# A change to a kernel

A Trainium2 kernel in raw Bass. Each change is traced through the code before it is run; then its result is given, and at the end why.

## The inputs

From the reference program:

~~~python
D_MODEL = 1024
BATCH = 1
SEQ = 256
DEPTH = 1
D_INNER = D_MODEL
M_WIDTH = D_INNER // 2
M_HEADS = 4
M_HEAD_DIM = M_WIDTH // M_HEADS
H_WIDTH = D_INNER - M_WIDTH
H_GROUPS = 8
HYENA_ORDER = 2
N_DIR = 2
CHUNK = 128
FILTER_EMB = 33
FILTER_HIDDEN = 64
N_SIN = 3
DECAY_TARGET = 1e-2
FAST_DECAY_PCT = 0.3
SLOW_DECAY_PCT = 1.5
D_FF = 4 * D_MODEL
N_GATE = 2 * N_DIR * M_HEADS
EPS = 1e-6
OFF_MQ = 0
OFF_MK = OFF_MQ + M_WIDTH
OFF_HV = OFF_MK + M_WIDTH
OFF_HX1 = OFF_HV + H_WIDTH
OFF_HX2 = OFF_HX1 + H_WIDTH
N_CONV = OFF_HX2 + H_WIDTH
OFF_MV = N_CONV
OFF_MO = OFF_MV + M_WIDTH
OFF_GATE = OFF_MO + M_WIDTH
N_IN = OFF_GATE + N_GATE
MIX_WIDTH = D_MODEL
ATTN_WIDTH = MIX_WIDTH // 2
POOL_WIDTH = MIX_WIDTH - ATTN_WIDTH
N_HEADS = 8
HEAD_DIM = ATTN_WIDTH // N_HEADS
DILATED_BRANCHES = ((128, 1), (512, 4), (2048, 16))
MAX_SPAN = 2048
Q_BLOCK = 128
POOL_WINDOWS = (2, 4, 8, 16)
POOL_GROUP = POOL_WIDTH // len(POOL_WINDOWS)
PEER_HEADS = 8
PEER_NKEYS = 128
N_MOD = 6
def setup_inputs(seed=0):
    out = dict(first_inputs(seed))
    for name, value in second_inputs(seed + 1).items():
        if name != "x":
            out[name + "_2"] = value
    return out
def setup_inputs(seed=0):
    import zlib
    import numpy as np
    out = dict(_drawn_inputs(seed))
    spreads = {}
    factors = {'b_ada_2': 7.25, 'norm1_g_2': 7.321, 'pool_scale_2': 5.168, 'norm2_g_2': 4.818}
    for name, (base, spread) in spreads.items():
        noise = np.random.default_rng([zlib.crc32(name.encode()), seed]).standard_normal(out[name].shape)
        drawn = base * np.exp(spread * noise) if base else spread * noise
        out[name] = __import__('jax').numpy.asarray(drawn.astype(out[name].dtype))
    for name, factor in factors.items():
        out[name] = (out[name] * factor).astype(out[name].dtype)
    return out
~~~

## The kernel

This version passes the check below. Parts that the changes do not touch are left out, as marked.

~~~python
import math
from contextlib import ExitStack
import numpy as np
import concourse.bass as bass
import concourse.mybir as mybir
P = 128
T = 256
TT = T // P
D = 1024
DC = D // P
FF = 4 * D
HALF = 512
HC = HALF // P
M_HEADS = 4
FILTER_EMB, FILTER_HIDDEN = 33, 64
A_HEADS, A_DIM = 8, 64
HEAD_ORDER = (0, 2, 4, 6, 1, 3, 5, 7)
BRANCHES = ((128, 1), (512, 4), (2048, 16))
WINDOWS = (2, 4, 8, 16)
PAD = 16
PEER_HEADS, NKEYS, TOPK = 8, 128, 16
SLOTS = PEER_HEADS * TOPK
N_MOD = 6
EPS = 1e-6
NEG = -1e30
LOWEST = -3.0e38
BESIDE = 48
GROUP = 4
RING = 4
TILE = D
F32 = mybir.dt.float32
F32R = mybir.dt.float32r
U32 = mybir.dt.uint32
ALU = mybir.AluOpType
ACT = mybir.ActivationFunctionType
AX = mybir.AxisListType
STREAM = {}
_at = 0
for _name, _n in (("conv", 20), ("ogate", 4), ("value", 4), ("out", 8), ("mlp_in", 32), ("mlp_out", 32),
                  ("qk", 8), ("pool_in", 4), ("value2", 4), ("out2", 8), ("peer_q", 16)):
    STREAM[_name] = _at
    _at += _n
N_TILES = _at
COLS = {}
_at = 0
for _name, _n in (("norm_mix_pre", DC), ("norm_mix_post", DC), ("norm_mlp_pre", DC), ("norm_mlp_post", DC),
                  ("tap0", 20), ("tap1", 20), ("tap2", 20), ("conv_b", 20), ("mlstm_norm", HC),
                  ("hyena_norm", HC), ("norm1", DC), ("pool_scale", HC), ("norm2", DC), ("final", DC),
                  ("b_ada", N_MOD * DC), ("c", DC), ("b_gates", 1), ("filt_b", 3), ("filt_freq", 3)):
    COLS[_name] = _at
    _at += _n
N_COLS = _at
CONST = {}
# ... lines 54 to 57 left out
N_CONST = _at
# ... lines 59 to 66 left out
COUNT_AT = A_HEADS * P + A_HEADS * T
ATT_COLS = COUNT_AT + HC * T
class Queue:
    def __init__(self, engine, sem):
        self.engine, self.sem, self.n, self.i, self.per = engine, sem, 32, None, 0
        engine.sem_inc(sem, self.n)
    def after(self, *steps):
        for sem, value in steps:
            self.engine.wait_ge(sem, value)
    def mark(self, instruction):
        instruction.then_inc(self.sem, 1)
        self.n += 1
        return (self.sem, self.n if self.i is None else self.n + self.i * self.per)
    def enter(self, i, per):
        self.i, self.per, self.first = i, per, self.n
    def again(self, i):
        self.i, self.n = i, self.first
    def leave(self, trips):
        assert self.n == self.first + self.per, (self.n - self.first, self.per)
        self.n = self.first + trips * self.per
        self.i = None
        return (self.sem, self.n)
    def before(self, nth):
        assert self.first + nth > self.per
        return (self.sem, self.i * self.per + (self.first + nth - self.per))
    def last(self):
        return (self.sem, self.n)
    def last_at(self, back=0):
        return (self.sem, self.i * self.per + (self.n + back))
def build(nc, x_d, tiles_d, u_d, v_d, ada_d, cols_d, const_d, const1_d, att_d, gate_w_d, f1_d, f23_d, f4_d,
          fbias_d, poolw_d, keys_d, out_d):
    ctx = ExitStack()
    with ctx:
        def sem(name):
            return ctx.enter_context(nc.semaphore(name))
        def sb(name, shape, stack=ctx, dt=F32):
            return stack.enter_context(nc.sbuf_tensor(name, [P, *shape], dt))
        PE = Queue(nc.tensor, sem("pe_steps"))
        VE = Queue(nc.vector, sem("vector_steps"))
        SE = Queue(nc.scalar, sem("scalar_steps"))
        GP = Queue(nc.gpsimd, sem("gpsimd_steps"))
        banks = [ctx.enter_context(nc.psum_tensor(f"bank{n}", [P, 512], F32)) for n in range(8)]
        freed = {}
        def free(*numbers):
            PE.after(*(freed[b] for b in numbers if b in freed))
        ring = sb("ring", [RING, TILE])
        cols = sb("cols", [N_COLS])
        const = sb("const", [N_CONST])
        xT = sb("xT", [DC, T])
        h_hi, h_lo = sb("h_hi", [DC, T], dt=F32R), sb("h_lo", [DC, T], dt=F32R)
        w_hi, w_lo = sb("w_hi", [2, TILE], dt=F32R), sb("w_lo", [2, TILE], dt=F32R)
        rstd = sb("rstd", [T])
        mod = sb("mod", [N_MOD * DC])
        gain = sb("gain", [DC])
        def col(name, c=0, n=1, rows=P):
            return cols[0:rows, COLS[name] + c:COLS[name] + c + n]
        def col_at(name, c):
            return cols[:, bass.ds(c + COLS[name], 1)]
        def cst(name, n, rows=P):
            return const[0:rows, CONST[name]:CONST[name] + n]
        ident, ones = cst("ident", P), cst("ones", P)
        ones_half, iota = cst("ones_half", P), cst("iota", P)
        eps_col = cst("eps", 1)
        def load(engine, name, out, in_):
            s = sem("loaded_" + name)
            engine.dma_start(out, in_).then_inc(s, 16)
            return (s, 16)
        tile_loaded = [sem(f"tile_loaded{k}") for k in range(RING)]
        half_used = sem("half_used")
        nc.tensor.sem_inc(half_used, 2 * RING)
        def fetch(k, j, source):
            nc.sync.wait_ge(half_used, 2 * j + 2)
            nc.sync.dma_start(ring[:, k, :], source.rearrange("a p n -> p (a n)")).then_inc(tile_loaded[k], 16)
        def arrived(k, j):
            return (tile_loaded[k], (j - k) * (16 // RING) + 16)
        def used(j, half=1):
            return (half_used, j * 2 + (half + 1 + 2 * RING))
        half_rounded, half_split = sem("half_rounded"), sem("half_split")
        whole = [0]
        def split(k, j, beside=None):
            nc.scalar.wait_ge(*arrived(k, j))
            rest = None
            if beside is not None:
                nc.scalar.wait_ge(*used(j - 2))
                rest = beside()
            for half in range(2):
                at = slice(half * HALF, (half + 1) * HALF)
                nc.scalar.wait_ge(*used(j - 2, half))
                nc.scalar.copy(w_hi[:, k % 2, at], ring[:, k, at]).then_inc(half_rounded, 1)
                nc.vector.wait_ge(half_rounded, (j - whole[0]) * 2 + (half + 1))
                if half == 0 and rest is not None:
                    rest()
                nc.vector.tensor_tensor(w_lo[:, k % 2, at], ring[:, k, at], w_hi[:, k % 2, at],
                                        ALU.subtract).then_inc(half_split, 1)
        def parts_of(j, half):
            return (half_split, (j - whole[0]) * 2 + (half + 1))
        def add_parts(out, weight, moving, start, stop):
            nc.tensor.matmul(out, weight[0], moving[0], start=start, stop=False)
            nc.tensor.matmul(out, weight[0], moving[1], start=False, stop=False)
            return nc.tensor.matmul(out, weight[1], moving[0], start=False, stop=stop)
        def product3(out, k, j, rhs, first=True, last=True):
            for half in range(2):
                PE.after(parts_of(j, half))
                for c in range(half * DC // 2, (half + 1) * DC // 2):
                    at = slice(c * P, (c + 1) * P)
                    mm = add_parts(out, (w_hi[:, k % 2, at], w_lo[:, k % 2, at]), rhs(c), first and c == 0,
                                   last and c == DC - 1)
                mm.then_inc(half_used, 1)
        def block(k, c):
            return ring[:, k, c * P:(c + 1) * P]
        def product(out, k, j, rhs, first=True, last=True):
            PE.after(arrived(k, j))
            for c in range(DC):
                mm = nc.tensor.matmul(out, block(k, c), rhs(c), start=first and c == 0, stop=last and c == DC - 1)
                if c % (DC // 2) == DC // 2 - 1:
                    mm.then_inc(half_used, 1)
        def h_parts(c):
            return h_hi[:, c, :], h_lo[:, c, :]
        def into_parts(src, at, ready):
            SE.after(*ready)
            s = SE.mark(nc.scalar.copy(h_hi[:, at:at + 2, :], src))
            VE.after(s)
            return VE.mark(nc.vector.tensor_tensor(h_lo[:, at:at + 2, :], src, h_hi[:, at:at + 2, :],
                                                   ALU.subtract))
        def linear(name, n, evict, queues, begin=None, last=False):
            trips = n // RING
            base = STREAM[name]
            free(*range(RING))
            def trip(i, follow=True):
                if begin is not None:
                    begin(i)
                for k in range(RING):
                    j = base + i * RING + k
                    fetch(k, j, tiles_d[bass.ds(j, 1)])
                for k in range(RING):
                    j = base + i * RING + k
                    q, nth = evict.frees[k]
                    PE.after(q.before(nth))
                    if follow or k < RING - 1:
                        split((k + 1) % RING, j + 1)
                    product3(banks[k][:, 0:T], k, j, h_parts)
                    evict(k, i * RING + k, banks[k][:, 0:T], used(j))
            with nc.Fori(0, trips - last) as i:
                for q, per in queues:
                    q.enter(i, per)
                trip(i)
            if last:
                for q, per in queues:
                    q.again(trips - 1)
                trip(trips - 1, False)
            steps = [q.leave(trips) for q, _ in queues]
            for k in range(RING):
                freed[k] = evict.frees[k][0].last()
            return steps
        def values(name, v_sb):
            base = STREAM[name]
# ... lines 223 to 238 left out
            return freed[t]
        def inverse_rms(src, sq, n_chunks, width, bank, ready, selector=None):
            SE.after(*ready)
            half = n_chunks // 2
# ... lines 243 to 256 left out
            return VE.mark(nc.vector.reciprocal(rstd[:, :], rstd[:, :]))
        def normalise(dst, src, gains, ready, shift=None):
            VE.after(*ready)
            for c in range(DC):
                s = VE.mark(nc.vector.scalar_tensor_tensor(dst[:, c, :], src[:, c, :], gains(c), rstd[:, :],
                                                           ALU.mult, ALU.mult))
            if shift is not None:
                VE.after(s)
                for c in range(DC):
                    s = VE.mark(nc.vector.tensor_scalar(dst[:, c, :], dst[:, c, :], shift(c), None, ALU.add))
            return s
        def normalise_into_parts(tmp, src, gains, ready, shift=None):
            VE.after(*ready)
            s = rounded = None
            for c in range(0, DC, 2):
                for n in (c, c + 1):
                    s = VE.mark(nc.vector.scalar_tensor_tensor(tmp[:, n, :], src[:, n, :], gains(n), rstd[:, :],
                                                               ALU.mult, ALU.mult))
                if shift is not None:
                    VE.after(s)
                    for n in (c, c + 1):
                        s = VE.mark(nc.vector.tensor_scalar(tmp[:, n, :], tmp[:, n, :], shift(n), None, ALU.add))
                SE.after(s)
                done, rounded = rounded, SE.mark(nc.scalar.copy(h_hi[:, c:c + 2, :], tmp[:, c:c + 2, :]))
                for step, at in ((done, c - 2), (rounded, c) if c == DC - 2 else (None, 0)):
                    if step:
                        VE.after(step)
                        s = VE.mark(nc.vector.tensor_tensor(h_lo[:, at:at + 2, :], tmp[:, at:at + 2, :],
                                                            h_hi[:, at:at + 2, :], ALU.subtract))
            return s
        loaded_cols = load(nc.scalar, "cols", cols[:, :], cols_d)
        loaded_x = load(nc.scalar, "x", xT[:, :, :], x_d)
        loaded_const = load(nc.scalar, "const", const[:, :], const_d)
        for q in (PE, VE, SE, GP):
            q.after(loaded_cols, loaded_const)
        SE.after(loaded_x)
        VE.after(loaded_x)
        with ExitStack() as one:
            c1 = sb("const1", [N_CONST1], one)
            cv = sb("cv", [20, T], one)
            v_sb = sb("v_sb", [TT, HALF], one)
            og = sb("og", [HC, T], one)
            mixT = sb("mixT", [DC, T], one)
            gate_w = sb("gate_w", [DC, 16], one)
            gates = sb("gates", [T], one)
            f1 = sb("f1", [FILTER_HIDDEN], one)
            f23 = sb("f23", [2, FILTER_HIDDEN], one)
            hid = sb("hid", [T], one)
            turns = sb("turns", [T], one)
# ... lines 306 to 308 left out
            f4 = ks[:, :, :, :].rearrange("p a b n -> p (a b n)")
            loaded_c1 = load(nc.scalar, "const1", c1[:, :], const1_d)
            loaded_f1 = load(nc.scalar, "filt_w1", f1[0:FILTER_EMB, :], f1_d)
            loaded_f23 = load(nc.scalar, "filt_w23", f23[0:FILTER_HIDDEN, :, :], f23_d)
            loaded_f4 = load(nc.scalar, "filt_w4", f4[0:FILTER_HIDDEN, :], f4_d)
            loaded_gw = load(nc.scalar, "gate_w", gate_w[:, :, :], gate_w_d)
            for q in (PE, VE):
                q.after(loaded_c1)
            PE.after(loaded_f1, loaded_f23, loaded_f4, loaded_gw)
            def c1v(name, n, rows=P):
                return c1[0:rows, CONST1[name]:CONST1[name] + n]
# ... lines 320 to 332 left out
            def filter_layer(n, lhsT, rhs, ready):
                H = FILTER_HIDDEN
# ... lines 335 to 366 left out
                def __call__(self, k, chunk, psum, done):
                    dst = cv[:, bass.ds(chunk, 1), :]
                    SE.after(done)
                    s = SE.mark(nc.scalar.activation(dst, psum.unsqueeze(1), ACT.Identity,
                                                     bias=col_at("conv_b", chunk), scale=col_at("tap1", chunk)))
                    VE.after(s)
                    right, left = dst[:, :, 1:T], dst[:, :, 0:T - 1]
                    s = VE.mark(nc.vector.scalar_tensor_tensor(right, psum[:, 0:T - 1].unsqueeze(1),
                                                               col_at("tap0", chunk), right, ALU.mult, ALU.add))
                    VE.after(s)
                    return VE.mark(nc.vector.scalar_tensor_tensor(left, psum[:, 1:T].unsqueeze(1),
                                                                  col_at("tap2", chunk), left, ALU.mult, ALU.add))
# ... lines 379 to 396 left out
            def row(name):
                return rows[name][0:M_HEADS, :, :]
# ... lines 399 to 406 left out
            def bank_row(b):
                return banks[b][0:M_HEADS, :].rearrange("p (d t) -> p d t", d=2)
# ... lines 409 to 420 left out
            def along(name, d):
                return rows[name][0:M_HEADS, 0, :] if d == 0 else rows[name][0:M_HEADS, 1, ::-1]
# ... lines 423 to 451 left out
            for order in range(2):
                for d, dst in ((0, kf), (1, kb)):
                    for t in range(TT):
# ... lines 455 to 460 left out
                        s = freed[b] = VE.mark(nc.vector.tensor_tensor(dst[:, order, t, :], banks[b][:, :],
                                                                       window[:, t, :], ALU.mult))
            nc.gpsimd.wait_ge(*s)
            nc.gpsimd.dma_start(kb[0:1, :, 0, :], fbias_d).then_inc(fbias_s, 16)
            VE.after((fbias_s, 16))
            s1 = VE.mark(nc.vector.tensor_tensor(ks[:, :, :, :], kf[:, :, :, :], kb[:, :, :, :], ALU.add))
# ... lines 467 to 472 left out
            def spectrum(dst, matrix, src, b):
                free(b)
                for t in range(TT):
                    mm = nc.tensor.matmul(banks[b][:, :], matrix(t), src(t), start=t == 0, stop=t == TT - 1)
                mm = PE.mark(mm)
                SE.after(mm)
                freed[b] = SE.mark(nc.scalar.copy(dst, banks[b][:, :]))
                return freed[b]
# ... lines 481 to 534 left out
            def mlstm_head(h):
                scores, peaks, negms, den = banks[4], banks[5], banks[6], banks[7]
                PE.after(qk_ready, rows_ready)
                free(4, 5, 6, 7)
                for t in range(TT):
                    mm = nc.tensor.matmul(scores[:, t * T:(t + 1) * T], cv[:, 16 + h, t * P:(t + 1) * P],
                                          cv[:, 12 + h, :], start=True, stop=True)
                sel = c1v("head_rows", M_HEADS * P, M_HEADS)[:, h * P:(h + 1) * P]
                nc.tensor.matmul(peaks[:, :], sel, rows["peak"][0:M_HEADS, :, :], start=True, stop=True)
                mm = PE.mark(nc.tensor.matmul(negms[:, :], sel, rows["negm"][0:M_HEADS, :, :], start=True,
                                              stop=True))
                VE.after(mm, ccol_ready)
                SE.after(mm)
                for t in range(TT):
                    s = freed[5] = VE.mark(nc.vector.tensor_tensor(k_tok[:, t, :], peaks[:, :], dir_mask[:, t, :],
                                                                   ALU.add))
                    SE.after(s)
                    for d in range(2):
                        at = (d * TT + t) * M_HEADS + h
                        e = SE.mark(nc.scalar.activation(k_tok[:, t, d * T:(d + 1) * T],
                                                         k_tok[:, t, d * T:(d + 1) * T], ACT.Exp,
                                                         bias=ccol[:, at:at + 1]))
                    VE.after(e)
                    s = VE.mark(nc.vector.scalar_tensor_tensor(
                        k_tok[:, t, :].rearrange("p (d n) -> p d n", d=2),
                        scores[:, t * T:(t + 1) * T].unsqueeze(1).to_broadcast([P, 2, T]), float(P) ** -0.5,
                        k_tok[:, t, :].rearrange("p (d n) -> p d n", d=2), ALU.mult, ALU.mult))
                g = freed[6] = SE.mark(nc.scalar.activation(guard[:, :], negms[:, :], ACT.Exp))
                PE.after(s)
                for t in range(TT):
                    mm = nc.tensor.matmul(den[:, :], ones, k_tok[:, t, :], start=t == 0, stop=t == TT - 1)
                summed = PE.mark(mm)
                for t in range(TT):
                    mm = nc.tensor.matmul(scores[:, :], v_sb[:, t, h * P:(h + 1) * P], k_tok[:, t, :],
                                          start=t == 0, stop=t == TT - 1)
                nums = PE.mark(mm)
                VE.after(summed, g)
                s = VE.mark(nc.vector.scalar_tensor_tensor(parts[:, :], den[:, :], -1.0, guard[:, :], ALU.mult,
                                                           ALU.max))
                VE.after(s)
                s = VE.mark(nc.vector.tensor_tensor(parts[:, :], den[:, :], parts[:, :], ALU.max))
                VE.after(s)
                freed[7] = s
                s = VE.mark(nc.vector.reciprocal(parts[:, :], parts[:, :]))
                VE.after(s, nums)
                s = freed[4] = VE.mark(nc.vector.tensor_tensor(parts[:, :], scores[:, :], parts[:, :], ALU.mult))
                VE.after(s)
                out = VE.mark(nc.vector.tensor_tensor(hm[:, h, :], parts[:, 0:T], parts[:, T:2 * T], ALU.add))
                return out
# ... lines 584 to 601 left out
            zT = scratch[:, 4:8, :]
            for c in range(HC):
                dst = banks[c][:, 0:T]
                free(c)
                for n, (mat, y) in enumerate(((inv_cos, yr), (inv_sin, yi))):
                    for f in range(TT):
                        mm = nc.tensor.matmul(dst, y[:, f, c * P:(c + 1) * P], mat[:, f, :], start=n + f == 0,
                                              stop=n + f == TT)
                mm = PE.mark(mm)
                VE.after(mm)
                z_ready = freed[c] = VE.mark(nc.vector.tensor_tensor(zT[:, c, :], dst, cv[:, 8 + c, :], ALU.mult))
            mlstm_head(3)
            VE.after(VE.last(), og_ready)
            hm_ready = VE.mark(nc.vector.tensor_tensor(hm[:, :, :], hm[:, :, :], og[:, :, :], ALU.mult))
            sq4 = scratch[:, 0:4, :]
            def group_norm(src, sums, n_group, dst, gain_name, ready, before):
                SE.after(*ready, *before)
                s = SE.mark(nc.scalar.activation(sq4, src, ACT.Square))
                PE.after(s)
                free(0, 1)
                for c in range(HC):
                    mm = nc.tensor.matmul(banks[c // 2][:, (c % 2) * T:(c % 2 + 1) * T], sums, sq4[:, c, :],
                                          start=True, stop=True)
                mm = PE.mark(mm)
                SE.after(mm)
                for b in range(2):
                    s = freed[b] = SE.mark(nc.scalar.activation(sq4[:, 2 * b:2 * b + 2, :],
                                                     banks[b][:, :].rearrange("p (a n) -> p a n", a=2), ACT.Sqrt,
                                                     bias=eps_col, scale=1.0 / n_group))
                VE.after(s)
                s = VE.mark(nc.vector.reciprocal(sq4, sq4))
# ... lines 633 to 636 left out
                return s
            s = group_norm(zT, ones_half, HALF // 8, lambda c: mixT[:, HC + c, :], "hyena_norm", [z_ready], [])
            for c in (0, 2):
                into_parts(mixT[:, HC + c:HC + c + 2, :], HC + c, [s])
# ... lines 641 to 646 left out
            class Copy:
                frees = [(SE, k + 1) for k in range(RING)]
                def __init__(self, dst):
                    self.dst = dst
                def __call__(self, k, chunk, psum, done):
                    SE.after(done)
                    return SE.mark(nc.scalar.copy(self.dst[:, bass.ds(chunk, 1), :], psum.unsqueeze(1)))
            def residual(y, gains, normed):
                s = normalise(y, y, gains, [normed])
                VE.after(s)
                return VE.mark(nc.vector.tensor_tensor(xT[:, :, :], xT[:, :, :], y[:, :, :], ALU.add))
            (y_ready,) = linear("out", DC, Copy(yT), [(SE, RING)])
            normed = inverse_rms(yT, scratch, DC, D, 4, [y_ready])
            x_ready = residual(yT, lambda c: col("norm_mix_post", c), normed)
            normed = inverse_rms(xT, scratch, DC, D, 4, [x_ready])
            h_ready = normalise_into_parts(scratch, xT, lambda c: col("norm_mlp_pre", c), [normed])
            PE.after(h_ready)
            mix_done = h_ready
        with ExitStack() as two:
            ff_hi, ff_lo = (sb(n, [FF // P, T], two, F32R) for n in ("ff_hi", "ff_lo"))
            yT = sb("yT2", [DC, T], two)
            scratch = sb("scratch2", [DC, T], two)
            NQ = N_MOD * D // 4
            ada_w = [sb(f"ada_w{b}", [NQ], two) for b in range(2)]
            acc = sb("acc", [N_MOD * D], two)
            sc = sb("silu_c", [DC], two)
            ada_loaded = [sem(f"ada_loaded{b}") for b in range(2)]
            SE.after(mix_done)
            VE.after(SE.mark(nc.scalar.activation(sc[:, :], col("c", 0, DC), ACT.Silu)))
            VE.after(VE.mark(nc.vector.memset(acc[:, :], 0.0)))
            GP.after(VE.last())
            def ada_load(half, i):
                for b in range(2):
                    q = 2 * half + b
                    nc.gpsimd.wait_ge(*VE.before(b + 1))
                    nc.gpsimd.dma_start(ada_w[b][:, :], ada_d[bass.ds(i, 1), :, q * NQ:(q + 1) * NQ]
                                        .rearrange("a p n -> p (a n)")).then_inc(ada_loaded[b], 16)
            def ada_add(half, i, b):
                q = 2 * half + b
                VE.after((ada_loaded[b], i * 16 + 16 + half * DC * 16))
                dst = acc[:, q * NQ:(q + 1) * NQ]
                VE.mark(nc.vector.scalar_tensor_tensor(dst, ada_w[b][:, :], sc[:, bass.ds(i, 1)], dst,
                                                       ALU.mult, ALU.add))
            relu = sb("relu", [RING, T], two)
            square = sb("square", [RING, T], two)
            class Relu2:
                frees = [(SE, 2 * k + 1) for k in range(RING)]
                def __call__(self, k, chunk, psum, done):
                    SE.after(done, GP.before(2 * k + 2))
                    s = SE.mark(nc.scalar.activation(relu[:, k, :], psum, ACT.Relu))
                    GP.after(s)
                    squared = GP.mark(nc.gpsimd.tensor_tensor(square[:, k, :], relu[:, k, :], relu[:, k, :],
                                                              ALU.mult))
                    SE.after(s)
                    rounded = SE.mark(nc.scalar.activation(ff_hi[:, bass.ds(chunk, 1), :], relu[:, k:k + 1, :],
                                                           ACT.Square))
                    GP.after(squared, rounded)
                    GP.mark(nc.gpsimd.tensor_tensor(ff_lo[:, bass.ds(chunk, 1), :], square[:, k:k + 1, :],
                                                    ff_hi[:, bass.ds(chunk, 1), :], ALU.subtract))
                    if k % 2:
                        VE.after(VE.before(k // 2 + 1))
                        ada_add(0, VE.i, k // 2)
            steps = linear("mlp_in", FF // P, Relu2(), [(SE, 2 * RING), (VE, 2), (GP, 2 * RING)],
                           lambda i: ada_load(0, i))
            PE.after(*steps)
            VE.after(VE.last())
            base = STREAM["mlp_out"]
            free(4)
            with nc.Fori(0, DC) as i:
                SE.enter(i, 1)
                VE.enter(i, 2)
                for k in range(RING):
                    fetch(k, base + i * RING + k, tiles_d[bass.ds(base + i * RING + k, 1)])
                PE.after(SE.before(SE.per))
                ada_load(1, i)
                for k in range(RING):
                    j = base + i * RING + k
                    split((k + 1) % RING, j + 1)
                    product3(banks[4][:, 0:T], k, j, lambda c: (ff_hi[:, k * DC + c, :], ff_lo[:, k * DC + c, :]),
                             first=k == 0, last=k == RING - 1)
                    if k % 2:
                        VE.after(VE.before(k // 2 + 1))
                        ada_add(1, i, k // 2)
                SE.after(used(base + i * RING + RING - 1))
                SE.mark(nc.scalar.copy(yT[:, bass.ds(i, 1), :], banks[4][:, 0:T].unsqueeze(1)))
            y_ready = freed[4] = SE.leave(DC)
            acc_ready = VE.leave(DC)
            normed = inverse_rms(yT, scratch, DC, D, 5, [y_ready])
            x_ready = residual(yT, lambda c: col("norm_mlp_post", c), normed)
            PE.after(acc_ready)
            free(6)
            for n in range(N_MOD * DC):
                mm = nc.tensor.matmul(banks[6][:, n:n + 1], acc[:, n * P:(n + 1) * P], ones[:, 0:1], start=True,
                                      stop=True)
            mm = PE.mark(mm)
            VE.after(mm)
            mod_ready = freed[6] = VE.mark(nc.vector.tensor_tensor(mod[:, :], banks[6][:, 0:N_MOD * DC],
                                                        col("b_ada", 0, N_MOD * DC), ALU.add))
            def modulation(n, c):
                return mod[:, n * DC + c:n * DC + c + 1]
            def adaptive(name, scale, shift, ready, sq):
                VE.after(*ready)
                s = VE.mark(nc.vector.scalar_tensor_tensor(gain[:, :], mod[:, scale * DC:(scale + 1) * DC], 1.0,
                                                           col(name, 0, DC), ALU.add, ALU.mult))
                normed = inverse_rms(xT, sq, DC, D, 5, ready)
                return normalise_into_parts(sq, xT, lambda c: gain[:, c:c + 1], [normed, s],
                                            lambda c: modulation(shift, c))
            h_ready = adaptive("norm1", 1, 0, [x_ready, mod_ready], scratch)
            PE.after(h_ready)
            SE.after(h_ready)
        with ExitStack() as three:
# ... lines 758 to 777 left out
                def __init__(self, dst):
                    self.dst = dst
                def __call__(self, k, chunk, psum, done):
                    SE.after(done)
                    return SE.mark(nc.scalar.copy(self.dst[:, bass.ds(chunk, 1), :], psum.unsqueeze(1)))
# ... lines 783 to 822 left out
            for t in range(TT):
                S = (t + 1) * P
# ... lines 825 to 866 left out
                        freed[b] = SE.mark(nc.scalar.copy(pT[:, k, 4 * g:4 * g + 4, :],
                                                              banks[b][:, :].rearrange("p (h s) -> p h s", h=4)))
                PE.after(freed[2 * t + 1])
                for n, h in enumerate(HEAD_ORDER):
                    lo = A_DIM * (h % 2)
                    bank, at = out_banks[h // 4], (h // 2 % 2) * T + t * P
                    for k in range(t + 1):
                        mm = nc.tensor.matmul(bank[lo:lo + A_DIM, at:at + P],
                                              v_sb[:, k, h * A_DIM:(h + 1) * A_DIM], pT[:, k, n, :],
                                              start=k == 0, stop=k == t)
                att_done = PE.mark(mm)
                SE.after(att_done)
            for b in range(2):
                att_ready = freed[6 + b] = SE.mark(nc.scalar.copy(mixT[:, 2 * b:2 * b + 2, :],
                                                   out_banks[b][:, :].rearrange("p (a n) -> p a n", a=2)))
                att_ready = into_parts(mixT[:, 2 * b:2 * b + 2, :], 2 * b, [att_ready])
            PE.after(att_ready)
            class AddGated:
                frees = [(VE, k + 1) for k in range(RING)]
                def __call__(self, k, chunk, psum, done):
                    VE.after(done)
                    dst = xT[:, bass.ds(chunk, 1), :]
                    return VE.mark(nc.vector.scalar_tensor_tensor(dst, psum.unsqueeze(1),
                                                                  mod[:, bass.ds(chunk + 2 * DC, 1)], dst,
                                                                  ALU.mult, ALU.add))
            (x_ready,) = linear("out2", DC, AddGated(), [(VE, RING)])
            h_ready = adaptive("norm2", 4, 3, [x_ready], scratch)
            PE.after(h_ready)
# ... lines 895 to 899 left out
        def view(at, a, b):
            return acts[:, at:at + DC, :].rearrange("p n t -> p (n t)").rearrange("p (a b) -> p a b", a=a)
# ... lines 902 to 908 left out
            def __call__(self, k, chunk, psum, done):
                SE.after(done)
                return SE.mark(nc.scalar.copy(pq[:, bass.ds(chunk, 1), :], psum.unsqueeze(1)))
        (pq_ready,) = linear("peer_q", 2 * PEER_HEADS, Copy3(), [(SE, RING)], last=True)
        PE.after(pq_ready, loaded_keys)
        with ExitStack() as four:
# ... lines 915 to 942 left out
            def activate(first, n, in_parts):
                base = N_TILES + first
                with nc.Fori(0, n // RING) as i:
                    SE.enter(i, RING)
                    for k in range(RING):
                        fetch(k, base + i * RING + k, u_d[bass.ds(i * RING + first + k, 1)])
                    for k in range(RING):
                        j = base + i * RING + k
                        PE.after(SE.before(k + 1))
                        if in_parts:
                            split((k + 1) % RING, j + 1)
                            product3(banks[k][:, 0:T], k, j, h_parts)
                        else:
                            product(banks[k][:, 0:T], k, j, lambda c: h_whole[:, c, :])
                        SE.after(used(j))
                        SE.mark(nc.scalar.activation(acts[:, bass.ds(i * RING + first + k, 1), :],
                                                     banks[k][:, 0:T].unsqueeze(1), ACT.Gelu))
                return SE.leave(n // RING)
            activate(0, BESIDE, False)
            whole[0] += BESIDE
            def top16(n, src, rest, values, indices, ready):
                VE.after(*ready)
                for r in range(n):
                    s = VE.mark(nc.vector.max(values(r, 0), src(r)))
                VE.after(s)
                for r in range(n):
                    VE.mark(nc.vector.max_index(indices(r, 0), values(r, 0), src(r)))
                    s = VE.mark(nc.vector.match_replace(rest(r), values(r, 0), src(r), LOWEST))
                VE.after(s)
                for r in range(n):
                    s = VE.mark(nc.vector.max(values(r, 1), rest(r)))
                VE.after(s)
                for r in range(n):
                    s = VE.mark(nc.vector.max_index(indices(r, 1), values(r, 1), rest(r)))
                return s
            def eight(a):
                return lambda r, half: a[:, r, 8 * half:8 * half + 8]
            for t in range(TT):
                src = score if t == 0 else second
                best_v, slot = best2[:, t, :, :], slot2[:, t, :, :]
                s = top16(2 * PEER_HEADS, lambda r: src[:, r, :], lambda r: left[:, r, :], eight(top_v),
                          eight(top_i), [scores_ready])
                VE.after(s)
# ... lines 986 to 1022 left out
            flat = best2[:, :, :, :].rearrange("p t h k -> p (t h) k")
            s = SE.mark(nc.scalar.activation(flat, flat, ACT.Exp))
            VE.after(s)
            zs = zsum[:, :, :].rearrange("p t h -> p (t h)")
            s = VE.mark(nc.vector.tensor_reduce(zs, flat, AX.X, ALU.add))
            VE.after(s)
            s = VE.mark(nc.vector.reciprocal(zs, zs))
            VE.after(s)
            for t in range(TT):
                s = VE.mark(nc.vector.tensor_tensor(
                    slot2[:, t, 1, :].rearrange("p (h k) -> p h k", h=PEER_HEADS), best2[:, t, :, :],
                    zsum[:, t, :].unsqueeze(2).to_broadcast([P, PEER_HEADS, TOPK]), ALU.mult))
            split(0, N_TILES + BESIDE)
            acts_ready = activate(BESIDE, NKEYS - BESIDE, True)
            PE.after(s)
            for t in range(TT):
                free(4 + t)
                for n in range(3):
                    mm = nc.tensor.transpose(banks[4 + t][:, n * P:(n + 1) * P], slot2[:, t, n, :], ident)
                mm = PE.mark(mm)
                VE.after(mm)
                slots_ready = freed[4 + t] = VE.mark(nc.vector.tensor_copy(
                    slotT[:, :, t * P:(t + 1) * P], banks[4 + t][:, 0:3 * P].rearrange("p (n k) -> p n k", n=3)))
        BODY = 4
        five = ctx.enter_context(ExitStack())
# ... lines 1048 to 1050 left out
        def gated_rows(b, at, wait_for):
            s = VE.mark(nc.vector.tensor_copy(now[b][:, :, :], slotT[:, 0:2, bass.ds(at, GROUP)]))
            VE.after(s, *wait_for)
            for n in range(GROUP):
                VE.mark(nc.vector.tensor_scalar(hot1[b][:, n, :], iota, now[b][:, 0, n:n + 1],
                                                now[b][:, 1, n:n + 1], ALU.is_equal, ALU.mult))
        GP.after(slots_ready)
        VE.after(slots_ready, acts_ready)
        PE.after(acts_ready)
# ... lines 1060 to 1065 left out
        with nc.Fori(0, trips) as i:
# ... lines 1067 to 1070 left out
            for b in range(BODY):
# ... lines 1072 to 1082 left out
                for n in range(GROUP):
                    mm = nc.tensor.matmul(banks[b][:, n * P:(n + 1) * P], hot2[b][:, n, :], hot1[b % 2][:, n, :],
                                          start=True, stop=True)
                ahead = PE.before(BODY) if b == 0 else PE.last_at()
                multiplied = PE.mark(mm)
                gated_rows((b + 1) % 2, at + GROUP, [ahead])
                VE.after(multiplied)
                dst = acts[:, :, bass.ds(at, GROUP)]
                VE.mark(nc.vector.tensor_tensor(dst, banks[b][:, :].rearrange("p (n e) -> p e n", n=GROUP), dst,
                                                ALU.mult))
        PE.leave(trips)
        gated = VE.leave(trips)
        GP.leave(trips)
        SE.leave(trips)
        PE.after(gated)
        zeros = cst("zeros", HALF)
        for b in range(4):
            nc.tensor.matmul(banks[b][:, :], zeros[:, 0:P], zeros, start=True, stop=False, skip_group_check=True)
        base = N_TILES + NKEYS
        five.close()
        g_hi, g_lo = sb("g_hi", [2, T], dt=F32R), sb("g_lo", [2, T], dt=F32R)
        def split_acts(k, n):
            src = acts[:, bass.ds(n, 1), :]
            b = slice(k % 2, k % 2 + 1)
            nc.scalar.copy(g_hi[:, b, :], src)
            return lambda: nc.vector.tensor_tensor(g_lo[:, b, :], src, g_hi[:, b, :], ALU.subtract)
        SE.after(gated)
        VE.after(SE.mark(nc.scalar.copy(g_hi[:, 0:1, :], acts[:, 0:1, :])))
        PE.after(VE.mark(nc.vector.tensor_tensor(g_lo[:, 0:1, :], acts[:, 0:1, :], g_hi[:, 0:1, :], ALU.subtract)))
        def add_experts(i, follow=True):
            for k in range(RING):
                fetch(k, base + i * RING + k, v_d[bass.ds(i * RING + k, 1)])
            for k in range(RING):
                j = base + i * RING + k
                if follow or k < RING - 1:
                    split((k + 1) % RING, j + 1, lambda: split_acts(k + 1, i * RING + k + 1))
                product_of_half_banks(k, j, (g_hi[:, k % 2, :], g_lo[:, k % 2, :]))
        def product_of_half_banks(k, j, gates):
            for half in range(2):
                PE.after(parts_of(j, half))
                for c in range(half * DC // 2, (half + 1) * DC // 2):
                    at = slice(c * P, (c + 1) * P)
                    out = banks[c // 2][:, (c % 2) * T:(c % 2 + 1) * T]
                    for w, g in ((w_hi, gates[0]), (w_hi, gates[1]), (w_lo, gates[0])):
                        mm = nc.tensor.matmul(out, w[:, k % 2, at], g, start=False, stop=False,
                                              skip_group_check=True)
                mm.then_inc(half_used, 1)
        with nc.Fori(0, NKEYS // RING - 1) as i:
            add_experts(i)
        add_experts(NKEYS // RING - 1, False)
        for b in range(4):
            mm = nc.tensor.matmul(banks[b][:, :], zeros[:, 0:P], zeros, start=False, stop=True,
# ... lines 1135 to 1145 left out
        stored = sem("stored")
        nc.sync.wait_ge(*out_ready)
        nc.sync.dma_start(out_d, outT).then_inc(stored, 16)
        nc.sync.wait_ge(stored, 16)
def constants():
    def pack(table, n_cols, parts):
        out = np.zeros((P, n_cols), np.float32)
        for name, a in parts.items():
            a = np.asarray(a, np.float64).astype(np.float32)
            out[:a.shape[0], table[name]:table[name] + a.shape[1]] = a
        return out
# ... lines 1157 to 1161 left out
    const = pack(CONST, N_CONST, {
        "ident": np.eye(P), "ones": np.ones((P, P)), "ones_half": (lanes[:, None] // 64 == lanes // 64) * 1.0,
        "iota": np.tile(lanes, (P, 1)), "eps": np.full((P, 1), EPS),
# ... lines 1165 to 1175 left out
    def by_tile(a):
        return a.reshape(TT, P, -1).transpose(1, 0, 2).reshape(P, -1)
# ... lines 1178 to 1199 left out
    for n in range(TT):
        S = (n + 1) * P
# ... lines 1202 to 1208 left out
    att.append(np.tile(counts.reshape(1, -1), (P, 1)))
    return const, const1, np.concatenate(att, axis=1).astype(np.float32)
def kernel(**inputs):
# ... lines 1212 to 1214 left out
    def by_chunk(w):
        return w.reshape(DC, P, -1, P).transpose(2, 1, 0, 3).reshape(-1, P, TILE)
    def by_rows(w):
        return w.reshape(RING, 2, P, HALF).transpose(0, 2, 1, 3).reshape(RING, P, TILE)
# ... lines 1219 to 1227 left out
    def put(name, v, rows=P):
        v = v.reshape(-1, rows).T
        cols[:rows, COLS[name]:COLS[name] + v.shape[1]] = v
# ... lines 1231 to 1242 left out
    const, const1, att = constants()
# ... lines 1244 to 1260 left out
    args = [nc.dram_tensor(k, v.shape, F32, kind="ExternalInput").ap() for k, v in arrays.items()]
    args.append(nc.dram_tensor("out", (P, DC, T), F32, kind="ExternalOutput").ap())
# ... lines 1263 to 1266 left out
~~~

## The check

Each version is built for the chip and then run in the instruction-level simulator with its race detector on. The run must end, and the outputs must be finite and agree with the reference within bounds. A version can fail by a data race, a semaphore race, a deadlock, NaN or inf, wrong values, a read of memory that it has not written, or a refusal by the build. The simulator fills memory that was never written with NaN and refuses most reads of bytes that still belong to an earlier tile.

## Change 1, to the kernel above

~~~diff
--- before.py
+++ after.py
@@ -24,7 +24,7 @@
 EPS = 1e-6
 NEG = -1e30
 LOWEST = -3.0e38
-BESIDE = 48
+BESIDE = 36
 GROUP = 4
 RING = 4
 TILE = D
@@ -131,6 +131,12 @@
             s = sem("loaded_" + name)
             engine.dma_start(out, in_).then_inc(s, 16)
             return (s, 16)
+        table_out = sb("table_out", [8])
+        tables = [0]
+        def load_table(function):
+            n = tables[0]
+            tables[0] += 1
+            SE.mark(nc.scalar.activation(table_out[:, n:n + 1], eps_col, function))
         tile_loaded = [sem(f"tile_loaded{k}") for k in range(RING)]
         half_used = sem("half_used")
         nc.tensor.sem_inc(half_used, 2 * RING)
@@ -188,16 +194,16 @@
             VE.after(s)
             return VE.mark(nc.vector.tensor_tensor(h_lo[:, at:at + 2, :], src, h_hi[:, at:at + 2, :],
                                                    ALU.subtract))
-        def linear(name, n, evict, queues, begin=None, last=False):
+        def linear(name, n, evict, queues, beside=None, last=False):
             trips = n // RING
             base = STREAM[name]
             free(*range(RING))
             def trip(i, follow=True):
-                if begin is not None:
-                    begin(i)
                 for k in range(RING):
                     j = base + i * RING + k
                     fetch(k, j, tiles_d[bass.ds(j, 1)])
+                    if beside is not None:
+                        beside(i, k)
                 for k in range(RING):
                     j = base + i * RING + k
                     q, nth = evict.frees[k]
@@ -284,13 +290,13 @@
                         s = VE.mark(nc.vector.tensor_tensor(h_lo[:, at:at + 2, :], tmp[:, at:at + 2, :],
                                                             h_hi[:, at:at + 2, :], ALU.subtract))
             return s
+        loaded_x = load(nc.sync, "x", xT[:, :, :], x_d)
+        loaded_const = load(nc.scalar, "const", const[:, :], const_d)
         loaded_cols = load(nc.scalar, "cols", cols[:, :], cols_d)
-        loaded_x = load(nc.scalar, "x", xT[:, :, :], x_d)
-        loaded_const = load(nc.scalar, "const", const[:, :], const_d)
-        for q in (PE, VE, SE, GP):
-            q.after(loaded_cols, loaded_const)
-        SE.after(loaded_x)
-        VE.after(loaded_x)
+        nc.sync.wait_ge(*loaded_x)
+        for q in (SE, PE, VE, GP):
+            q.after(loaded_cols, loaded_const, loaded_x)
+        load_table(ACT.Sqrt)
         with ExitStack() as one:
             c1 = sb("const1", [N_CONST1], one)
             cv = sb("cv", [20, T], one)
@@ -611,6 +617,7 @@
                 VE.after(mm)
                 z_ready = freed[c] = VE.mark(nc.vector.tensor_tensor(zT[:, c, :], dst, cv[:, 8 + c, :], ALU.mult))
             mlstm_head(3)
+            load_table(ACT.Sqrt)
             VE.after(VE.last(), og_ready)
             hm_ready = VE.mark(nc.vector.tensor_tensor(hm[:, :, :], hm[:, :, :], og[:, :, :], ALU.mult))
             sq4 = scratch[:, 0:4, :]
@@ -666,23 +673,26 @@
             ff_hi, ff_lo = (sb(n, [FF // P, T], two, F32R) for n in ("ff_hi", "ff_lo"))
             yT = sb("yT2", [DC, T], two)
             scratch = sb("scratch2", [DC, T], two)
-            NQ = N_MOD * D // 4
-            ada_w = [sb(f"ada_w{b}", [NQ], two) for b in range(2)]
+            NQ = N_MOD * D // (2 * RING)
+            ada_w = [sb(f"ada_w{b}", [NQ], two) for b in range(RING)]
             acc = sb("acc", [N_MOD * D], two)
             sc = sb("silu_c", [DC], two)
-            ada_loaded = [sem(f"ada_loaded{b}") for b in range(2)]
+            ada_loaded = [sem(f"ada_loaded{b}") for b in range(RING)]
             SE.after(mix_done)
             VE.after(SE.mark(nc.scalar.activation(sc[:, :], col("c", 0, DC), ACT.Silu)))
-            VE.after(VE.mark(nc.vector.memset(acc[:, :], 0.0)))
-            GP.after(VE.last())
-            def ada_load(half, i):
-                for b in range(2):
-                    q = 2 * half + b
-                    nc.gpsimd.wait_ge(*VE.before(b + 1))
-                    nc.gpsimd.dma_start(ada_w[b][:, :], ada_d[bass.ds(i, 1), :, q * NQ:(q + 1) * NQ]
-                                        .rearrange("a p n -> p (a n)")).then_inc(ada_loaded[b], 16)
+            load_table(ACT.Sqrt)
+            GP.after(mix_done)
+            VE.after(GP.mark(nc.gpsimd.memset(acc[:, :], 0.0)))
+            nc.sync.wait_ge(*SE.last())
+            nc.sync.wait_ge(*GP.last())
+            def ada_load(half, i, b):
+                q = RING * half + b
+                nc.sync.wait_ge(*VE.before(b + 1))
+                nc.sync.dma_start(ada_w[b][:, :], ada_d[bass.ds(i, 1), :, q * NQ:(q + 1) * NQ]
+                                  .rearrange("a p n -> p (a n)")).then_inc(ada_loaded[b], 16)
             def ada_add(half, i, b):
-                q = 2 * half + b
+                VE.after(VE.before(b + 1))
+                q = RING * half + b
                 VE.after((ada_loaded[b], i * 16 + 16 + half * DC * 16))
                 dst = acc[:, q * NQ:(q + 1) * NQ]
                 VE.mark(nc.vector.scalar_tensor_tensor(dst, ada_w[b][:, :], sc[:, bass.ds(i, 1)], dst,
@@ -703,30 +713,26 @@
                     GP.after(squared, rounded)
                     GP.mark(nc.gpsimd.tensor_tensor(ff_lo[:, bass.ds(chunk, 1), :], square[:, k:k + 1, :],
                                                     ff_hi[:, bass.ds(chunk, 1), :], ALU.subtract))
-                    if k % 2:
-                        VE.after(VE.before(k // 2 + 1))
-                        ada_add(0, VE.i, k // 2)
-            steps = linear("mlp_in", FF // P, Relu2(), [(SE, 2 * RING), (VE, 2), (GP, 2 * RING)],
-                           lambda i: ada_load(0, i))
+                    ada_add(0, VE.i, k)
+            steps = linear("mlp_in", FF // P, Relu2(), [(SE, 2 * RING), (VE, RING), (GP, 2 * RING)],
+                           lambda i, k: ada_load(0, i, k))
             PE.after(*steps)
             VE.after(VE.last())
             base = STREAM["mlp_out"]
             free(4)
             with nc.Fori(0, DC) as i:
                 SE.enter(i, 1)
-                VE.enter(i, 2)
+                VE.enter(i, RING)
                 for k in range(RING):
                     fetch(k, base + i * RING + k, tiles_d[bass.ds(base + i * RING + k, 1)])
+                    ada_load(1, i, k)
                 PE.after(SE.before(SE.per))
-                ada_load(1, i)
                 for k in range(RING):
                     j = base + i * RING + k
                     split((k + 1) % RING, j + 1)
                     product3(banks[4][:, 0:T], k, j, lambda c: (ff_hi[:, k * DC + c, :], ff_lo[:, k * DC + c, :]),
                              first=k == 0, last=k == RING - 1)
-                    if k % 2:
-                        VE.after(VE.before(k // 2 + 1))
-                        ada_add(1, i, k // 2)
+                    ada_add(1, i, k)
                 SE.after(used(base + i * RING + RING - 1))
                 SE.mark(nc.scalar.copy(yT[:, bass.ds(i, 1), :], banks[4][:, 0:T].unsqueeze(1)))
             y_ready = freed[4] = SE.leave(DC)
@@ -876,6 +882,7 @@
                                               start=k == 0, stop=k == t)
                 att_done = PE.mark(mm)
                 SE.after(att_done)
+            load_table(ACT.Sqrt)
             for b in range(2):
                 att_ready = freed[6 + b] = SE.mark(nc.scalar.copy(mixT[:, 2 * b:2 * b + 2, :],
                                                    out_banks[b][:, :].rearrange("p (a n) -> p a n", a=2)))
@@ -958,6 +965,7 @@
                         SE.mark(nc.scalar.activation(acts[:, bass.ds(i * RING + first + k, 1), :],
                                                      banks[k][:, 0:T].unsqueeze(1), ACT.Gelu))
                 return SE.leave(n // RING)
+            load_table(ACT.Gelu)
             activate(0, BESIDE, False)
             whole[0] += BESIDE
             def top16(n, src, rest, values, indices, ready):
@@ -1032,6 +1040,7 @@
                 s = VE.mark(nc.vector.tensor_tensor(
                     slot2[:, t, 1, :].rearrange("p (h k) -> p h k", h=PEER_HEADS), best2[:, t, :, :],
                     zsum[:, t, :].unsqueeze(2).to_broadcast([P, PEER_HEADS, TOPK]), ALU.mult))
+            load_table(ACT.Gelu)
             split(0, N_TILES + BESIDE)
             acts_ready = activate(BESIDE, NKEYS - BESIDE, True)
             PE.after(s)
@@ -1106,6 +1115,7 @@
             b = slice(k % 2, k % 2 + 1)
             nc.scalar.copy(g_hi[:, b, :], src)
             return lambda: nc.vector.tensor_tensor(g_lo[:, b, :], src, g_hi[:, b, :], ALU.subtract)
+        load_table(ACT.Sqrt)
         SE.after(gated)
         VE.after(SE.mark(nc.scalar.copy(g_hi[:, 0:1, :], acts[:, 0:1, :])))
         PE.after(VE.mark(nc.vector.tensor_tensor(g_lo[:, 0:1, :], acts[:, 0:1, :], g_hi[:, 0:1, :], ALU.subtract)))
~~~

### Trace

1. Hunks in order.
 - `BESIDE` 48 → 36: trip counts of both `activate` calls, `whole[0]`, tile indices.
 - `table_out` [P, 8] and `load_table`: one ScalarE activation and one SE mark per call.
 - `linear`: `begin(i)` becomes `beside(i, k)` after each `fetch`, on the sync queue.
 - Start: x is loaded from `nc.sync`, sync waits for it, all four queues wait on three loads, then a Sqrt table.
 - Sqrt table after `mlstm_head(3)`.
 - Block two: `NQ` 1536 → 768, four `ada_w` buffers and `ada_loaded` semaphores, `acc` cleared by GpSimd, two new sync waits, `ada_load` moved to sync, self-wait inside `ada_add`.
 - `Relu2` and the mlp_out loop: four VE marks per trip.
 - Tables after attention, before both activates, and before the expert sum.

2. `table_out` columns: Sqrt at start 0, after the heads 1, in two 2, after attention 3, Gelu 4 and 5, final Sqrt 6. Seven calls use seven of the eight columns. Every printed call stands outside a `Fori` and outside `for t`, so no `per` assertion sees an extra mark. The input `eps_col` lies in `const`, and `q.after(loaded_cols, loaded_const, loaded_x)` precedes the first call. Nobody reads `table_out`.

3. Start. The sync queue issues the x load and then waits for its own semaphore to reach 16; nothing in that load depends on another engine. The waits on PE, VE, SE and GP are supersets of the old ones. This place cannot stall.

4. `BESIDE` = 36. `activate(0, 36)` runs 9 trips and `activate(36, 92)` runs 23, both exact. The stream lengths sum to 20+4+4+8+32+32+8+4+4+8+16 = 140 = `N_TILES`. `split(0, 176)`: 176 is a multiple of 4, so slot 0 and `w_hi` half 0 match. The product path increments `half_used` twice per tile, as the split path does. It makes no splits, and 36 tiles are skipped by `whole[0] += BESIDE`. Consistent.

5. Ada sizes. 768·8 = 6144 = `N_MOD * D`. The last slice is q = 7, 5376:6144. Four buffers of 3072 bytes equal the former two of 6144, so there is no growth. `ada_loaded[b]` targets: half 0, i = 0 gives 16; i = 7 gives 128; half 1, i = 0 gives 144. One load per b per trip over 8 + 8 trips delivers just that.

6. Can a load overwrite `ada_w[b]` while it is read? `VE.before(b + 1)` with per 4 is i·4 + first + b + 1 − 4. At i = 3, b = 2 that is first + 11, which is the mark of add 2 of trip 2 (first + 8 + 3). In mlp_out at i = 0, first has grown by 32 with no mark between, so the value names trip 7's add b. The reuse is ordered. The same value inside `ada_add` orders the read of `acc` after the previous write to that slice.

7. Memory of block two laid over block one. GpSimd waits `mix_done` before its memset, and VE waits for that memset. `memset` on SBUF is legal on GpSimd. The loads into `ada_w` stand behind `nc.sync.wait_ge(*SE.last())` and `nc.sync.wait_ge(*GP.last())`, both later than `mix_done`. As a matter of data hazards this is closed. Yet these are new waits on the queue that also issues every weight tile, so which tiles must that queue still deliver for SE to reach that count?

8. Tile positions: conv 0, ogate 20, value 24, out 28, mlp_in 36. `linear("out", DC, Copy(yT), [(SE, RING)])` leaves `last` False, so every trip has `follow=True`. DC = 8 gives 2 trips: tiles 28..31 and 32..35. In trip 1 at k = 3, j = 35, the code runs `split((k + 1) % RING, j + 1)`, that is `split(0, 36)`.

9. The first act of `split(0, 36)` is `nc.scalar.wait_ge(*arrived(0, 36))`: `tile_loaded[0]` ≥ 36·4 + 16 = 160. Slot 0 receives tiles 0, 4, ..., 36, ten loads of 16, so 160 needs tile 36 itself. After tile 32 the count is 144.

10. Who fetches tile 36? In `linear("mlp_in", ...)`, trip 0, k = 0: `fetch(k, j, ...)` with j = 36, on `nc.sync`. Its own condition is `half_used` ≥ 74, which is tile 32 consumed (used(32) = 64 + 2 + 8 = 74); PE gives that without tile 36, since tile 32's halves are split in trip 1's earlier steps. In the earlier code the sync queue therefore went straight from tile 35 to tile 36, ahead of everything in between.

11. Now the sync program between the out loop and that fetch contains `nc.sync.wait_ge(*SE.last())`. `SE.last()` is the mark of `load_table(ACT.Sqrt)` in block two. On the scalar engine that mark lies after the wait of step 9, after the evict of tile 35, after both `inverse_rms` calls and after `SE.after(mix_done)`. ScalarE's stream is in order; the Trainium skill's PSUM page calls the ScalarE queue strict FIFO, and each engine has its own instruction stream.

12. Cycle: ScalarE stands at `tile_loaded[0]` ≥ 160; only the sync queue's fetch of tile 36 brings the last 16; the sync queue stands at the SE count that ScalarE can produce only past that wait. Could another instruction raise `tile_loaded[0]`? `fetch` is its only printed user of `.then_inc(tile_loaded[k], 16)`, and any extra load of slot 0 would upset the exact counts of all later waits, including those of `linear("mlp_in")`. The GP wait has the same shape, since `GP.after(mix_done)` depends on the same scalar work.

13. Does the cycle depend on timing? The count stops at 144 on every schedule, because the sync queue is one program. The loop bodies of `linear` for mlp_in are never reached.

14. Remaining places. In a trip of mlp_in sync would issue fetch(0), ada_load(0), and so on; ada_load(3) waits for add 3 of the preceding trip, which on VectorE follows the split of tile 0 of this trip, already fetched first. That interleaving has no cycle. The later table loads write only their own columns. The left-out parts of `inverse_rms` and `group_norm` do not bear on the cycle.

15. Weighing: no race, shape or space fault is found before block two. The circular wait between the scalar and sync queues is certain and is met at the last tile of "out". The forecast is that the kernel stops there in a deadlock.

Verdict before the run: it deadlocks (chance of passing: 3 in 100).

### Result

The version deadlocked.

~~~text
DeadlockException: Deadlock detected!
simulate(): machine quiescent with 39 timeline(s) still parked — deadlock:
  core 0 I-1830: parked on SemWait { wait: SyncWait { sync_type: semaphore, id: 104, ant_name: Some("tile_loaded0"), wait_mode: sem_ge_reg, wait_value: None, wait_reg: Some("Activation_tmp_1826") }, receive_overhead_ns: 4 }
  core 0 I-1840: parked on SemWait { wait: SyncWait { sync_type: semaphore, id: 109, ant_name: Some("half_rounded"), wait_mode: sem_ge_reg, wait_value: None, wait_reg: Some("DVE_tmp_1837") }, receive_overhead_ns: 7 }
  core 0 I-1911: parked on SemWait { wait: SyncWait { sync_type: semaphore, id: 102, ant_name: Some("scalar_steps"), wait_mode: sem_ge_imm, wait_value: Some(128), wait_reg: None }, receive_overhead_ns: 29 }
[cut]
~~~

## Trying a fix

Steps 8 to 13 found this: I-1830 waits on `tile_loaded0`, which only tile 36 completes. The message is cut. Both waits must follow `fetch` of tile 36 yet precede the first `ada_w` load, hence inside `ada_load`, with counts taken beforehand.

~~~diff
--- before.py
+++ after.py
@@ -684,8 +684,9 @@
             GP.after(mix_done)
             VE.after(GP.mark(nc.gpsimd.memset(acc[:, :], 0.0)))
-            nc.sync.wait_ge(*SE.last())
-            nc.sync.wait_ge(*GP.last())
+            cleared = (SE.last(), GP.last())
             def ada_load(half, i, b):
                 q = RING * half + b
+                for step in cleared:
+                    nc.sync.wait_ge(*step)
                 nc.sync.wait_ge(*VE.before(b + 1))
                 nc.sync.dma_start(ada_w[b][:, :], ada_d[bass.ds(i, 1), :, q * NQ:(q + 1) * NQ]
~~~

Tile 36 is now issued before sync waits, so `split(0, 36)` can pass and ScalarE can reach the awaited mark. The counts are fixed before `enter`, and both semaphores only rise, so repeated waits in both loops hold. Each load still follows the earlier users of its bytes. A left-out wait or a fault in the shifted mark counts could still show, but the printed waits form no further cycle. Chance of passing: 86 in 100.

The patched version passed the check.

The pass confirms that the stop came from the two waits standing before the `fetch` of tile 36; it was not run on a chip. The patch cures the fault and gives up no part of the change: every `ada_w` load still follows both steps, and their repeats in later trips are already met. No other printed place needs mending. No hunk was tested alone.

## Why change 1 failed

The rule comes from the code: each queue is one ordered program, so a wait on sync holds back every `fetch` written after it. Before the change the ada loads sat on GpSimd behind `GP.after(VE.last())`, which protected the reused memory without holding up the weight tiles. A chip would hang too; the Trainium skill, on debugging hangs, lists an unsatisfiable set of semaphore waits as a cause.

The trace in hindsight. The forecast was right, and by the real cause. Steps 8 to 12 decided it.

Step 10 is false in "tile 32's halves are split in trip 1's earlier steps". `split(0, 32)` is called in trip 0 at k = 3, with j = 31; trip 1 at k = 0 only multiplies tile 32. The conclusion there stands.

No second fault showed. The patched version's pass bears out in the simulator what the trace found of `BESIDE` = 36, the four ada buffers and the table loads, which it keeps. Beyond the printed lines, the cycle needs only that no left-out line adds an extra load of slot 0, which step 12 argues from the exact counts.

To carry over. When a wait is added to a queue that also issues prefetches, check whether the step it waits for depends, directly or through other engines, on a tile that this queue fetches later, above all where a loop's last trip looks one tile beyond its own stream.
